# Two-layer block: joint attention, bidirectional state-space mixer, modulated gated feed-forward networks

A Trainium2 kernel in Tile, and a series of changes to it. Each change is traced through the code, then its result is given.

The kernel keeps the latent and context streams transposed on chip and runs a layer with attention and a feed-forward, then a layer with a state-space mixer and a feed-forward. Most matrix products use F32R operands split into a high and a low part, and `mm3` forms three TensorE products in PSUM; later feed-forward tiles use a seven-product scheme over quarter blocks (`up7`). In the two-stream feed-forward, `up` or `up7` makes one hidden tile per `f`, and `flush` sends a finished group of tiles through `down`, scaled by `gate`, into the residual. Meanwhile `side`, a `Background`, steps `ada_dve`, which builds the remaining modulation vectors on VectorE one `[P, 1]` column at a time, and later `sums_of_both`, which prepares block sums on GpSimd. Tile derives waits and slot reuse from the order in which the code is traced, so where each generator step falls among the other calls decides which value a reader gets.

## The inputs

The reference program's inputs, by name, type and shape:

~~~text
x: float32 [1, 512, 1024]
c: float32 [1, 1024]
ctx: float32 [1, 256, 1024]
c_ctx: float32 [1024]
ada_w: float32 [2, 1024, 6144]
ada_b: float32 [2, 6144]
norm_mix_w: float32 [2, 1024]
norm_ffn_w: float32 [2, 1024]
attn_w_qkv: float32 [1, 1024, 1536]
attn_q_norm: float32 [1, 64]
attn_k_norm: float32 [1, 64]
attn_w_o: float32 [1, 1024, 1024]
ssd_w_in: float32 [1, 1024, 6208]
ssd_conv_w: float32 [1, 5, 4096]
ssd_conv_b: float32 [1, 4096]
ssd_dt_bias_f: float32 [1, 8, 4]
ssd_dt_bias_b: float32 [1, 8, 4]
ssd_a_log_f: float32 [1, 8, 4]
ssd_a_log_b: float32 [1, 8, 4]
ssd_d: float32 [1, 8, 4]
ssd_norm_w: float32 [1, 2048]
ssd_w_out: float32 [1, 2048, 1024]
ffn_w_up: float32 [2, 1024, 5632]
ffn_conv_w: float32 [2, 3, 2816]
ffn_conv_b: float32 [2, 2816]
ffn_w_down: float32 [2, 2816, 1024]
~~~

## The kernel

This version passes the check below. Parts that the changes do not touch are left out, as marked.

~~~python
from contextlib import ExitStack
import numpy as np
import concourse.bass as bass
from concourse import mybir
P = 128
F32 = mybir.dt.float32
F32R = mybir.dt.float32r
AF = mybir.ActivationFunctionType
ALU = mybir.AluOpType
AX = mybir.AxisListType
PSUM = bass.MemoryType.PSUM
D = 1024
KT = D // P
L = 512
C = 256
T = L + C
HD = 64
NH = 16
NKV = 4
FF = 2816
NFT = FF // P
EPS = 1e-6
PC = {}
_n = 0
def _col(name, n):
    global _n
    PC[name] = _n
    _n += n
# ... lines 29 to 33 left out
NEARLY = _n
# ... lines 35 to 38 left out
for _i in range(2):
    for _t in range(3):
        _col(f"fw{_i}{_t}", NFT)
    _col(f"fb{_i}", NFT)
for _t in range(5):
    _col(f"sw{_t}", 32)
# ... lines 45 to 49 left out
NPAR = _n
CST_IDENT, CST_BLK, CST_SEL, CST_COS, CST_SIN = 0, 128, 130, 132, 132 + L
NCST = 132 + 2 * L
class Ctx:
    pass
def t3(g, name, dt=F32, n=T):
    return g.t3p.tile([P, n], dt, tag="t3", bufs=g.n3, name=name)
def t4(g, name, dt=F32):
    return g.p.tile([P, 1024], dt, tag="t4", bufs=10, name=name)
def _r(ap):
    return ap.bitcast(F32)
def split(g, src, hi, lo, lo_engine="dve", pin=False):
    nc = g.nc
    keep = g.tc.keep_in_program_order if pin else lambda i: i
    cast = keep(nc.scalar.copy(hi, src))
    eng = nc.vector if lo_engine == "dve" else nc.gpsimd
    keep(eng.tensor_tensor(lo, src, _r(hi), ALU.subtract))
    return cast
def load_w(g, dram, lo_engine="dve", pin=False, after=None):
    st = t4(g, "wst")
    wh = t4(g, "wh", F32R)
    wl = t4(g, "wl", F32R)
    g.nc.sync.dma_start(st, dram)
    cast = split(g, st, wh, wl, lo_engine=lo_engine, pin=pin)
    if after:
        behind(g, cast, after)
    return wh, wl
def mm3(g, w, outs, first, last):
    wh, wl = w
    mm = g.nc.tensor.matmul
    for out, (ah, al) in outs:
        mm(out, wh, ah, start=first, stop=False)
        mm(out, wh, al, start=False, stop=False)
    for out, (ah, al) in outs:
        mm(out, wl, ah, start=False, stop=last)
def ada(g, src, layer, chunks, m0, nm, big=True):
# ... lines 86 to 89 left out
    for k0 in range(0, KT, per):
        n = min(per, KT - k0)
        t = t4(g, "wada") if big else t3(g, "wada")
        t = t[:, : n * cols]
        nc.sync.dma_start(t, src[:, k0 * cols : (k0 + n) * cols])
        st += [t[:, k * cols : (k + 1) * cols] for k in range(n)]
    yield 0
    ps = Bank(g, "ps_ada")
    n = cols // 4
    for k in range(KT):
        for j in range(4):
            nc.tensor.matmul(ps[32 * j : 32 * j + 32, 0:n], g.sc32[:, k, :], st[k][:, j * n : (j + 1) * n],
                             start=k == 0, stop=k == KT - 1)
    tr = g.t3p.tile([P, 512], F32, tag="t2", bufs=6, name="ada_tr")[:, 0:n]
    nc.vector.transpose(tr, ps[:, 0:n])
    yield BREAK
    tr = tr.rearrange("p (a m r) -> p a m r", a=len(chunks), r=32)
    for i, ch in reversed(list(enumerate(chunks))):
        modulation(g, tr[:, i, :, 0:2], layer, ch, m0, nm)
    yield BREAK
def modulation(g, ps, layer, ch, m0, nm, nv=2):
    nc = g.nc
    c0 = PC[f"adab{layer}"] + ch * KT + m0
    md = g.mod[layer][ch][:, m0 : m0 + nm, :nv]
    nc.vector.tensor_tensor(md, ps, g.par[:, c0 : c0 + nm].unsqueeze(2).broadcast_to([P, nm, nv]), ALU.add)
    if ch in (1, 4):
        n0 = PC[("nmix" if ch == 1 else "nffn") + str(layer)] + m0
        nc.vector.scalar_tensor_tensor(g.moda[layer][ch][:, m0 : m0 + nm, :nv], md, 1.0,
                                       g.par[:, n0 : n0 + nm].unsqueeze(2).broadcast_to([P, nm, nv]),
                                       ALU.add, ALU.mult)
def ada_dve(g):
    nc = g.nc
    cb = g.t3p.tile([P, D], F32, name="cb"), raw(g, "cb")
    for v in range(2):
        nc.sync.dma_start(cb[v], g.I["cflat"][:, v * D : (v + 1) * D].broadcast_to([P, D]))
        follow(g, nc.scalar.activation(cb[v], cb[v], AF.Silu))
    for layer, ch, nv in [(0, 5, 2)] + [(1, ch, 2 if ch < 2 else 1) for ch in range(6)]:
        md = g.mod[layer][ch]
        for m in range(KT):
            w = g.t3p.tile([P, D], F32, tag="wada", bufs=2, name="wada")
            nc.sync.dma_start(w, g.I["adaT"][(ch + 1 if layer else 0) * KT + m])
            for v in range(nv):
                junk = w if v == nv - 1 else g.tb[:, 12 * T - D :]
                g.tc.keep_in_program_order(nc.vector.scalar_tensor_tensor(
                    junk, w, 1.0, cb[v], ALU.mult, ALU.mult, accum_out=md[:, m, v : v + 1]))
                yield
        modulation(g, md[:, :, :nv], layer, ch, 0, KT, nv)
        g.pairs_done = (layer, ch) == (1, 1) or g.pairs_done
FAST = range(9, NFT), range(7, NFT)
def raw(g, name):
    return g.t3p.tile([P, 1024], F32, tag="raw", bufs=4, name=name)
class Background:
    def __init__(self, g, often):
        self.g, self.often, self.t, self.i = g, often, iter(()), 0
    def __iter__(self):
        return self
    def __next__(self):
        i, self.i = self.i, self.i + 1
        if i < 50 or i % 2 == 0:
            next(self.often, None)
        for _ in range(2 if self.g.pairs_done else 1):
            next(self.t, None)
    def finish(self):
        for _ in self.often:
            pass
BREAK = object()
class Fill:
    def __init__(self):
        self.q, self.cool, self.left = [], {}, 0.0
    def add(self, gen):
        self.q.append(gen)
    def run(self, us):
        self.left = min(self.left, 0.0) + us
        self.cool = {g: n - 1 for g, n in self.cool.items() if n > 1}
        for g in list(self.q):
            while self.left > 0 and g not in self.cool:
                r = next(g, None)
                if r is None:
                    self.q.remove(g)
                    break
                if r is BREAK:
                    self.cool[g] = 3
# ... lines 172 to 174 left out
    def require(self, gen):
        for _ in gen:
            pass
        if gen in self.q:
            self.q.remove(gen)
    def drain(self):
        for g in self.q:
            for _ in g:
                pass
        self.q = []
def follow(g, bi):
    if g.last_act is not None:
        g.tc.add_manual_dep(bi.ins, g.last_act.ins.name, mybir.DependencyInfo(
            mybir.DependencyClass.NoSync, mybir.DependencyReason.DATA), reason="order of tables")
    g.last_act = bi
def behind(g, bi, other):
    g.tc.add_manual_dep(bi.ins, other.ins.name, mybir.DependencyInfo(
        mybir.DependencyClass.NoSync, mybir.DependencyReason.DATA), reason="kept behind")
def ln_exp(g):
    follow(g, g.nc.scalar.preload_act_table_set("natural_log_exp_and_others"))
def rstd_rows(g, sq, n, cols, width, name, bank):
# ... lines 196 to 205 left out
    small = lambda nm: g.p.tile([P, nt * c], F32, tag="rst", bufs=8, name=nm)
# ... lines 207 to 231 left out
def parts(x, a=0, b=1 << 30):
    x = x if isinstance(x, list) else [x]
    out, c = [], 0
    for ap in x:
        n = ap.shape[-1]
        lo, hi = max(a, c), min(b, c + n)
        if lo < hi:
            out.append((ap[:, lo - c : hi - c], lo - a, hi - a))
        c += n
    return out
def wide(g, m):
    return tuple(g.hb[:, (2 * m + i) * T : (2 * m + i + 1) * T] for i in range(2))
def both(g, m):
    return tuple(tuple(t[:, a:b] for t in wide(g, m)) for a, b in ((0, L), (L, T)))
def single(g, m):
    return tuple(g.hb[:, (2 * m + i) * L : (2 * m + i + 1) * L] for i in range(2))
def modulated(g, hl, x, rs, a, b, layer, ca, cb, v, m, pool=False, also=iter(())):
    nc = g.nc
    n = b - a
    t = t3(g, "ht", n=n)
    for ap, c0, c1 in parts(x[m], a, b):
        nc.vector.scalar_tensor_tensor(t[:, c0:c1], ap, g.moda[layer][ca][:, m, v : v + 1], rs[:, c0:c1],
                                       ALU.mult, ALU.mult)
    bias = g.mod[layer][cb][:, m, v : v + 1]
    hi, lo = (h[:, a:b] for h in hl)
    if pool:
        nc.scalar.activation(t, t, AF.Identity, bias=bias)
        nc.scalar.copy(hi, t)
        nc.gpsimd.tensor_tensor(lo, t, _r(hi), ALU.subtract)
        return
    nc.scalar.activation(hi, t, AF.Identity, bias=bias)
    next(also, None)
    nc.vector.scalar_tensor_tensor(lo, t, bias, _r(hi), ALU.add, ALU.subtract)
SEGS = {1: [(1, 0, C)], 0: [(0, 0, L // 2), (0, L // 2, L)]}
def ending(streams):
    return [s for i in reversed(range(len(streams))) for s in SEGS[i]]
def S(g, name):
    return g.ps.tile([P, 1024], F32, tag="S", bufs=2, name=name)
def Bank(g, name):
    return g.ps.tile([P, 512], F32, tag="B", bufs=4, name=name)
class Norm:
    def __init__(self, g, layer, ca, cb, streams, name):
        self.g, self.a, self.name, self.streams = g, (layer, ca, cb), name, streams
        self.h = list(zip(*(both(g, m) for m in range(KT)))) if len(streams) > 1 else [[single(g, m) for m in range(KT)]]
        self.acc = {}
    def sq(self, seg, x, m):
# ... lines 278 to 286 left out
        if m == 7:
            nc.vector.tensor_tensor(acc, acc, self.acc[seg, 0], ALU.add)
        (nc.vector if m == 7 else nc.gpsimd).tensor_tensor(acc, acc, sq, ALU.add)
    def gen(self, seg, x, lag=2):
        i, a, b = seg
# ... lines 292 to 303 left out
def gemm_in(g, tiles, h, off, segs):
    for run in segs:
        for ps, w in tiles:
            for k in range(KT):
                ks = slice(k * P, (k + 1) * P)
                mm3(g, (w[0][:, ks], w[1][:, ks]),
                    [(ps[:, off[i] + a : off[i] + b], tuple(t[:, a:b] for t in h[i][k])) for i, a, b in run],
                    k == 0, k == KT - 1)
                yield
def firsts(g, *units):
    return [load_w(g, u) for u in units]
def first_tiles(g, ws, norm, bg):
    ends = ending(norm.streams)
    tiles = [(S(g, "ps_first"), w) for w in ws]
    for _ in gemm_in(g, tiles, norm.h, (0, L), [[s] for s in ends]):
        next(bg, None)
    for _ in bg:
        pass
    return [ps for ps, _ in tiles]
def attention(g, fill, X, late):
# ... lines 324 to 326 left out
    t2 = lambda name, dt=F32: g.t3p.tile([P, 512], dt, tag="t2", bufs=6, name=name)
    hl, hc = zip(*(both(g, m) for m in range(KT)))
    for ch in (3, 4, 5):
        g.mod[1][ch] = g.p.tile([P, KT, 2], F32, name=f"mod1{ch}")
# ... lines 331 to 333 left out
    ET = mybir.EngineType
# ... lines 335 to 340 left out
    def slab_tile(name):
        if not spare:
            return t3(g, name, F32R)
        tag, bufs, n = spare.pop(0)
        return g.t3p.tile([P, n], F32R, tag=tag, bufs=bufs, name=name)[:, :W6]
    def slab():
        k = len(slabs)
        slabs.append(None)
        st = t4(g, "wst")[:, :W6]
        nc.sync.dma_start(st, I["wslab"][k])
        yield
        slabs[k] = hi, lo = slab_tile("wsh"), slab_tile("wsl")
# ... lines 353 to 360 left out
    next(loads[0])
    nc.sync.dma_start(g.cst[:, CST_BLK:], I["cst"][:, CST_BLK:CST_COS])
    for m in range(1, 5):
        next(mods[m])
        next(loads[m])
        if m == 2:
            for a in range(0, KT, 4):
                nc.sync.dma_start(X[:, a : a + 4, L:], I["ctxT"][a * P : (a + 4) * P].rearrange("(k p) t -> p k t", p=P))
    nc.sync.dma_start(g.par[:, NEARLY:], I["par"][:, NEARLY:])
    warm = Bk("warm")
    def warmth(n, c=1):
        for _ in range(n):
            nc.tensor.matmul(warm[:, : c * P], g.ones, g.ones.unsqueeze(1).broadcast_to([P, c, P]), start=True, stop=True)
# ... lines 374 to 430 left out
    g.qn8 = g.const.tile([P, 1], F32, name="qn8")
# ... lines 432 to 434 left out
    def k_step(m, j, out, h):
        wh, wl = (w[:, j * P : (j + 1) * P] for w in slabs[m])
        if m == j == 0 and h is hl:
            nc.tensor.matmul(out, wh, h[m][0], start=True, stop=False)
            nc.tensor.matmul(out, wl, h[m][0], start=False, stop=False)
            for hf in halves:
                nc.tensor.matmul(out[:, hf], wh, h[m][1][:, hf], start=False, stop=False)
            return
        mm3(g, (wh, wl), [(out, h[m])], m == 0, m == KT - 1)
    for m in range(KT):
# ... lines 445 to 451 left out
        for j in range(6):
            if m + 1 < KT and j == (0 if m else 1):
                next(mods[m + 1])
            k_step(m, j, pl[j], hl)
            if m + 1 < KT:
                if j == 0:
                    next(loads[m + 1])
                if j == 1:
                    next(mods[m + 1])
                    modulated(g, hl[m + 1], xs[0], rsl, 0, L, 0, 1, 0, 0, m + 1, also=loads[m + 1])
            if m in (1, 2) and j == 2:
                sqc = sqc if m > 1 else t3(g, "sqc", n=C)
                for a in range(4 * m - 4, 4 * m):
# ... lines 465 to 468 left out
            if m == j == 3:
                norm = rstd_rows(g, sqc, C, g.ones[:, :1], D, "a", Bk)
                next(norm)
            if m >= 4 and j == 1:
                for a in (2 * m - 8, 2 * m - 7):
                    modulated(g, hc[a], xs[1], rsc, 0, C, 0, 1, 0, 1, a, pool=True)
    for _ in mods:
        next(_, None)
    man.__exit__(None, None, None)
    nc.sync.dma_start(g.cs, I["cst"][:, CST_COS:])
    raw = [t3(g, f"raw{j}") for j in range(6)]
    for j in range(6):
        nc.scalar.copy(raw[j][:, :L], pl[j])
    wv = []
    vt = [g.t3p.tile([P, NKV * HD], F32, name=f"v{t}") for t in range(T // P)]
    def values():
        for t in range(T // P):
            h, c0 = (hl, t * P) if t < 4 else (hc, t * P - L)
            ps = Bk("ps_v")
            for k in range(KT):
                w = tuple(w[:, (k % 4) * 256 : (k % 4 + 1) * 256] for w in wv[k // 4])
                ah, al = (a[:, c0 : c0 + P] for a in h[k])
                for i, (s, mv) in enumerate(((ah, w[0]), (ah, w[1]), (al, w[0]))):
                    nc.tensor.matmul(ps[:, :256], s, mv, start=k == 0 and i == 0, stop=k == KT - 1 and i == 2)
                yield 0.32
            nc.scalar.copy(vt[t], ps[:, :256])
    def normed(qs, gain, eng):
# ... lines 496 to 499 left out
        for b in range(4):
            nc.sync.dma_start(sw[32 * (b ^ 1) : 32 * (b ^ 1) + 32], qs[32 * b : 32 * b + 32, :L])
        eng.tensor_tensor(qs[:, :L], qs[:, :L], g.cos, ALU.mult)
        eng.tensor_tensor(sw, sw, g.sin, ALU.mult)
# ... lines 504 to 510 left out
    def keys(j, qs, eng):
        yield from normed(qs, kn, eng)
        nat = t3(g, f"kh{j}", F32R), t3(g, f"kl{j}", F32R)
        swp = t3(g, f"khs{j}", F32R), t3(g, f"kls{j}", F32R)
        split(g, qs, *nat)
        for a, b in zip(swp, nat):
            for e in range(2):
                nc.sync.dma_start(_r(a)[S64[e]], _r(b)[S64[1 - e]])
        k2[2 * j], k2[2 * j + 1] = (nat, swp), (swp, nat)
        yield 0
# ... lines 521 to 523 left out
    def qproj(p):
        st = t4(g, "wst")
        nc.sync.dma_start(st, I["wq"][p - 4])
        yield
        w = t4(g, "wh", F32R), t4(g, "wl", F32R)
# ... lines 529 to 541 left out
    def queries(p, eng):
        qs = qraw[p]
        yield from normed(qs, g.qn8, eng)
        qprep[p] = t3(g, "qh", F32R), t3(g, "ql", F32R)
        cast = split(g, qs, *qprep[p])
        if p == 7:
            behind(g, cast, exps[-1])
        yield 0
    onesr = g.const.tile([P, P], F32R, name="onesr")
    nc.scalar.copy(onesr, g.ones)
    id2 = g.const.tile([P, HD], F32, name="id2")
    for h in S64:
        nc.gpsimd.tensor_copy(id2[h], g.ident[h, h])
    small = lambda name, dt=F32: g.p.tile([P, 2, T // P], dt, tag="mx", bufs=4, name=name)
    class Pair:
        def __init__(self, p):
            self.p, self.kv = p, p // 2
            self.todo = []
        def maxima(self):
            qh, kh = qprep[self.p][0], [h for h, _ in k2[self.kv]]
            lat, ctx, mz = small("ma"), small("mb"), small("mz")
            def scores(ts, k0, n, out):
                ps = Sb("ps_m")
                for i, t in enumerate(ts):
                    for e in range(2):
                        nc.tensor.matmul(ps[:, 512 * e + n * i : 512 * e + n * i + n], qh[S64[e], t * P : (t + 1) * P],
                                         kh[e][S64[e], k0 : k0 + n], start=True, stop=True)
                nc.vector.reduce_max(out[:, :, ts[0] : ts[-1] + 1], ps.rearrange("p (e t k) -> p e t k", e=2, k=n),
                                     axis=AX.X, negate=True)
# ... lines 571 to 573 left out
            for t in (0, 2):
# ... lines 575 to 579 left out
                if t:
# ... lines 581 to 584 left out
                    self.diag = g.t3p.tile([P, T], F32R, tag="mrow", bufs=2, name=f"diag{self.p}")
# ... lines 586 to 590 left out
        def steps(self):
            (qh, ql), kk = qprep[self.p], k2[self.kv]
            po = acc = None
            o = g.t3p.tile([P, T], F32, tag="o", bufs=2, name=f"o{self.p}")
            def values(po, pr, t, off, n, first, last):
                v = vt[t][:, self.kv * HD : (self.kv + 1) * HD]
                for e in range(2):
                    nc.tensor.matmul(po[S64[e], :n], v, pr[:, 512 * e + off : 512 * e + off + n], start=first, stop=last)
# ... lines 599 to 608 left out
            def later_lat(po, pr, t, acc):
                values(po, pr, t, 0, L, t == 0, t == 5)
                if t == 5:
                    final(po, Bk("ps_sum"), acc, o[:, :L])
            def later_ctx(pr, acc):
                pc = Bk("ps_oc")
                for t in range(2):
                    values(pc, pr, 4 + t, C * t, C, t == 0, t == 1)
                final(pc[:, :C], pc[:, C:], acc, o[:, L:])
                if self.p < 6:
                    nc.sync.dma_start(odram[self.p], o)
            prev = None
            for t in range(7):
                ps, pr = Sb("ps_s"), g.t3p.tile([P, 1024], F32, tag="pr", bufs=3, name="pr")
# ... lines 623 to 633 left out
                elif t == 1:
                    acc = g.t3p.tile([P, 1024], F32, tag="acc", bufs=1, name="acc")
# ... lines 636 to 657 left out
    for gen in early:
        for _ in gen:
            next(vals)
            next(vals)
    qgen = {p: queries(p, nc.gpsimd) for p in range(1, 8)}
    kgen = keys(1, raw[3], nc.gpsimd)
    g.oT = []
    odram = [g.dp.tile([P, T], F32, name=f"odram{p}") for p in range(6)]
    od, wos = {}, []
    def ofetch(p):
        od[p] = t3(g, f"od{p}")
        nc.sync.dma_start(od[p], odram[p])
    def osplit(p):
        hl_, hc_ = both(g, p)
        o = od.pop(p) if p < 6 else g.o[p]
        for a, b, h in ((0, L, hl_), (L, T, hc_)):
            behind(g, split(g, o[:, a:b], *h), exps[-1])
        g.oT.append((hl_, hc_))
# ... lines 676 to 727 left out
    for p in range(NH // 2):
# ... lines 729 to 731 left out
        for t, todo in enumerate(pairs[p].steps()):
# ... lines 733 to 736 left out
            if p < 6:
# ... lines 738 to 745 left out
                continue
            if p == 6 and t < 5:
                if t < 4:
                    ofetch(t + 1)
                osplit(t)
                wos.append(load_w(g, I["w_o"][t * P : (t + 1) * P], after=exps[-1]))
            if p == 6 and t == 2:
                late(wos[:3], (0, 1, 2))
            if p == 6 and t == 4:
                late(wos[3:], (3, 4))
            if p == 7 and t == 2:
                ofetch(5)
            if p == 7 and t == 3:
                osplit(5)
                osplit(6)
            if p == 6 and t < 3:
                spread(1.9)
                if t == 2:
# ... lines 764 to 772 left out
def down(g, ws, acts, gate, streams, x, order, norm=None, ms=range(KT), side=iter(()), lead=False):
    nc = g.nc
    bg = iter(())
    def products(m, ps, ks):
        cols = slice(m * P, (m + 1) * P)
        for i, a, b, o in ps:
            for k in ks:
                wh, wl = ws[k]
                mm3(g, (wh[:, cols], wl[:, cols]), [(o, tuple(t[:, a:b] for t in acts[k][i]))],
                    k == 0, k == len(ws) - 1)
    tiles = lambda group: [(i, a, b, Bank(g, f"ps_d{i}")[:, : b - a]) for i, a, b in group]
    ready = {}
    for n, group in enumerate(order):
        for m in ms:
            if lead and n == 0:
                if m % 4 == 0:
                    for j in range(m, m + 4):
# ... lines 790 to 809 left out
def ffn(g, layer, streams, x, h, first, nxt=None, side=iter(()), after=()):
    nc, I = g.nc, g.I
    ns = len(streams)
    tot = sum(n for n, _ in streams)
    off = [0, L]
    cw = [g.par[:, PC[f"fw{layer}{t}"] : PC[f"fw{layer}{t}"] + NFT] for t in range(3)]
    cb = g.par[:, PC[f"fb{layer}"] : PC[f"fb{layer}"] + NFT]
    whole = [[(i, 0, n) for i, (n, _) in enumerate(streams)]]
    def gemm(t):
        if t % NFT == 0:
            ps = first[t // NFT]
        else:
            w = load_w(g, I["wup"][layer, t], after=g.root if t % NFT == 1 else None)
            if t % NFT == 1:
                out = []
                for i in range(ns):
                    ps = Bank(g, "ps_up1")
                    for _ in gemm_in(g, [(ps, w)], h, (0, 0), [[s] for s in whole[0] if s[0] == i]):
                        pass
                    out.append((ps, [i]))
                return [(ps[:, : streams[i][0]], off[i], off[i] + streams[i][0], i) for ps, (i,) in out]
            ps = S(g, "ps_up")
            for _ in gemm_in(g, [(ps, w)], h, off, [[s] for s in whole[0]]):
                pass
        return [(ps[:, :tot], 0, tot, None)]
    def hidden():
        gap = 48 * (ns - 1)
        pair = [g.t3p.tile([P, (tot + gap + 63) // 64 * 64], F32R, tag="hd", bufs=6 if nxt else 9, name=nm)
                for nm in ("hdh", "hdl")]
        return [tuple(t[:, off[i] + i * gap : off[i] + streams[i][0] + i * gap] for t in pair) for i in range(ns)]
    def up(f):
        pg = gemm(f)
        cv = t3(g, "cv", n=tot)
        w0, w1, w2 = (c[:, f : f + 1] for c in cw)
        for ps, a, b, _ in pg:
            nc.scalar.activation(cv[:, a:b], ps, AF.Identity, scale=w1, bias=cb[:, f : f + 1])
        for i in range(ns):
            a, b = off[i], off[i] + streams[i][0]
            ps, o = next((ps, o) for ps, o, e, j in pg if j in (None, i))
            nc.vector.scalar_tensor_tensor(cv[:, a + 1 : b], ps[:, a - o : b - o - 1], w0, cv[:, a + 1 : b], ALU.mult, ALU.add)
            nc.vector.scalar_tensor_tensor(cv[:, a : b - 1], ps[:, a - o + 1 : b - o], w2, cv[:, a : b - 1], ALU.mult, ALU.add)
        follow(g, nc.scalar.activation(cv, cv, AF.Silu))
        some = (3, 3, 3, 3, 1, 3)[f] if ns > 1 and f < 6 else 1
        for _ in range(some):
            next(side, None)
        pu = gemm(NFT + f)
        for _ in range(some):
            next(side, None)
        ahead(f + 1)
        hd = t3(g, "hd", n=tot)
        for ps, a, b, _ in pu:
            nc.vector.tensor_tensor(hd[:, a:b], cv[:, a:b], ps, ALU.mult)
        hls = hidden()
        for i in range(ns):
            split(g, hd[:, off[i] : off[i] + streams[i][0]], *hls[i])
        return hls
    half = tot // 2
    x_, y_ = slice(0, half), slice(half, tot)
    fast = FAST[layer]
    mats = [wide(g, k) if ns > 1 else h[0][k] for k in range(KT)]
    cut = lambda pairs, s: [tuple(t[:, s] for t in pair) for pair in pairs]
    K2 = KT // 2
    B = {"11": cut(mats[:K2], x_), "21": cut(mats[K2:], x_), "22": cut(mats[K2:], y_), "t": [[], [], [], []]}
    def sums_of_h():
        for k in range(K2):
            (ah, al), (bh, bl) = h[0][k], h[0][k + K2]
            a, b = t3(g, "ha", n=L), t3(g, "hb", n=L)
            for o, hi, lo in ((a, ah, al), (b, bh, bl)):
                nc.vector.tensor_tensor(o, _r(hi), _r(lo), ALU.add)
            t12, t34 = t3(g, "t12", n=L), t3(g, "t34", n=L)
            nc.vector.tensor_tensor(t12[:, x_], a[:, x_], a[:, y_], ALU.subtract)
            nc.vector.tensor_tensor(t34[:, x_], b[:, y_], a[:, y_], ALU.subtract)
            nc.vector.scalar_tensor_tensor(t12[:, y_], b[:, y_], -1.0, t12[:, x_], ALU.mult, ALU.subtract)
            nc.vector.scalar_tensor_tensor(t34[:, y_], t12[:, y_], -1.0, b[:, x_], ALU.mult, ALU.subtract)
            for i, t in enumerate((t12, t34)):
                pair = single(g, KT + k) if i else tuple(g.t3p.tile([P, L], F32R, tag="T", bufs=KT, name=nm)
# ... lines 886 to 890 left out
    def sums_of_both():
        op = lambda o, u, v, f=ALU.subtract: nc.gpsimd.tensor_tensor(o, u, v, f)
        for k in range(K2):
            while k and not g.pairs_done:
                yield
            (ah, al), (bh, bl) = mats[k], mats[k + K2]
# ... lines 897 to 907 left out
            for i, src in enumerate((by, ay, bx)):
                c0 = (3 * k + i) * tot
                assert c0 + tot <= 12 * T - D or g.pairs_done
                hi, lo = (g.tb[:, c0 + j * half : c0 + (j + 1) * half] for j in range(2))
                nc.gpsimd.tensor_copy(hi, src)
                op(lo, src, _r(hi))
                B["t"][i + 1].append((hi, lo))
                yield
    def last_sums():
        for k in range(K2):
            (xh, xl), (yh, yl) = (tuple(t[:, c] for t in mats[k]) for c in (x_, y_))
            t = t3(g, "ha")
            u, v = t[:, x_], t[:, y_]
            nc.vector.tensor_tensor(u, _r(xh), _r(yh), ALU.subtract)
            nc.vector.tensor_tensor(v, _r(xl), _r(yl), ALU.subtract)
            nc.vector.tensor_tensor(u, u, v, ALU.add)
            split(g, u, yh, yl)
            B["t"][0].append((yh, yl))
    sums = {}
    def ahead(f):
        if f not in fast:
            return
        x, y = slice(0, 512), slice(512, 1024)
        a, b = (raw(g, "raw") if ns > 1 else t4(g, "raw") for _ in range(2))
        nc.gpsimd.dma_start(b, I["wup"][layer, f])
        nc.gpsimd.dma_start(a, I["wup"][layer, NFT + f])
        add = lambda o, u, v: nc.gpsimd.tensor_tensor(o, u, v, ALU.add)
        add(b[:, y], b[:, x], b[:, y])
        add(b[:, x], a[:, x], b[:, x])
# ... lines 937 to 939 left out
    def weights7(f):
# ... lines 941 to 943 left out
        if f == fast[0]:
            g.t3p.tile([P, 16], F32, name="shift")
        for tag, bufs, src in (("wa", 8, None), ("wa", 8, sums[f][0]), ("wb", 4, sums[f][1])):
            if src is None:
                src = t4(g, "wst")
                nc.sync.dma_start(src, I["wup"][layer, NFT + f])
            pair = tuple(g.t3p.tile([P, 1024], F32R, tag=tag, bufs=bufs, name=nm) for nm in ("wh", "wl"))
            split(g, src, *pair)
            w.append(pair)
        st = t4(g, "wst")[:, x]
        nc.sync.dma_start(st, I["wup"][layer, f, :, 512:])
        a22 = g.t3p.tile([P, 1024], F32R, tag="wc", bufs=2, name="wh")
        split(g, st, a22[:, x], a22[:, y])
# ... lines 957 to 959 left out
    def quarters(f):
        d1, d2 = sums.pop(f)
        made = {}
        def quarter(name):
            if name not in made:
                if name == "11":
                    st = t4(g, "wst")
                    nc.sync.dma_start(st, I["wup"][layer, NFT + f])
                    made["1"] = st
                elif name == "22":
                    st = t4(g, "wst")[:, :512]
                    nc.sync.dma_start(st, I["wup"][layer, f, :, 512:])
                src = {"11": lambda: st[:, :512], "12": lambda: made["1"][:, 512:], "22": lambda: st,
                       "s3": lambda: d1[:, :512], "s1": lambda: d1[:, 512:],
# ... lines 974 to 979 left out
    def product(out, w, moving, first):
        mm = nc.tensor.matmul
        wh, wl = w
        for k, (ah, al) in enumerate(moving):
            ks = slice(k * P, (k + 1) * P)
            for i, (u, v) in enumerate(((wh, ah), (wh, al), (wl, ah))):
                mm(out, u[:, ks], v, start=first and k == i == 0, stop=k == K2 - 1 and i == 2,
                   skip_group_check=not first)
    def up7(f, prev, last=False):
        w = quarters(f) if ns > 1 else weights7(f)
        ps = S(g, "ps_up")
        a, b, c = ps[:, :half], Bank(g, "ps_up2")[:, :half], ps[:, 512 : 512 + half]
        G, U = t3(g, "cg", n=tot), t3(g, "hd", n=tot)
        def second():
            product(b, w("12"), B["21"], True)
            nc.vector.tensor_tensor(U[:, x_], U[:, x_], b, ALU.add)
        def fourth():
            product(a, w("22"), B["t"][3], False)
            nc.scalar.activation(G[:, x_], a, AF.Identity, scale=-1.0)
        def third():
            product(c, w("s4"), B["22"], False)
            nc.vector.tensor_tensor(U[:, y_], U[:, y_], c, ALU.add)
        def taps():
            cv = t3(g, "cv", n=tot)
            w0, w1, w2 = (t[:, f : f + 1] for t in cw)
            nc.scalar.activation(cv, G, AF.Identity, scale=w1, bias=cb[:, f : f + 1])
            for i in range(ns):
                o, e = off[i], off[i] + streams[i][0]
                nc.vector.scalar_tensor_tensor(cv[:, o + 1 : e], G[:, o : e - 1], w0, cv[:, o + 1 : e], ALU.mult, ALU.add)
# ... lines 1009 to 1011 left out
        def finish(cv):
            nc.vector.tensor_tensor(U, U, cv, ALU.mult)
            acts[f] = hidden()
            for i, pair in enumerate(acts[f]):
                split(g, U[:, off[i] : off[i] + streams[i][0]], *pair)
        product(a, w("11"), B["11"], True)
        nc.scalar.copy(U[:, x_], a)
        product(c, w("s1"), B["t"][0], True)
        if not last:
            next(prev, None)
        product(a, w("s2"), B["t"][1], False)
        nc.scalar.copy(U[:, y_], a)
        next(prev, None)
        ahead(f + 1)
        if not last:
            second()
        product(a, w("s3"), B["t"][2], False)
        nc.scalar.copy(G[:, y_], a)
        nc.vector.scalar_tensor_tensor(G[:, y_], c, -1.0, G[:, y_], ALU.mult, ALU.subtract)
        if last:
            next(prev, None)
            fourth()
            cv = taps()
            second()
            third()
            finish(cv)
            return iter(())
        def tail():
            fourth()
            yield
            third()
            finish(taps())
            yield
        return tail()
    gate = g.mod[layer][5]
    segs, f = [], 0
    for n in [2] * 9 + [1, 3] if nxt else [2] * 11:
        segs.append(range(f, f + n))
        f += n
    acts, pend, wf = {}, None, []
    def flush(fs, order, norm=None, after=None, side=side, lead=False):
        ws = [load_w(g, I["wdown"][layer, f * P : (f + 1) * P]) for f in fs]
        if after:
            wf.extend(firsts(g, *after))
        return down(g, ws, [acts.pop(f) for f in fs], gate, streams, x, order, norm, side=side, lead=lead)
    tail = iter(())
    tsums = sums_of_h()
    for fs in segs:
        for j, f in enumerate(fs):
            if nxt and f == 4:
                side.t = sums_of_both()
            if f not in fast:
                acts[f] = up(f)
            else:
                tail = up7(f, tail, last=bool(nxt) and f == NFT - 1)
                if nxt:
                    for _ in range(2):
                        next(side)
            if not nxt and 0 < f < 5:
                next(tsums)
            if nxt and f == fast[0] - 1:
                assert g.pairs_done
                for _ in side.t:
                    pass
                last_sums()
            if j == 0 and pend and (nxt or f < NFT - 2):
                flush(pend, whole)
        if not nxt and f == NFT - 1:
            flush(pend, whole, side=tail)
        pend = fs
    if nxt:
        side.finish()
        g.phn.close()
        g.t3p, g.n3 = g.phn.enter_context(g.tc.tile_pool(name="pn", bufs=1)), 18
        ln_exp(g)
    return flush(pend, [[s] for s in ending(streams)], nxt, after, lead=bool(nxt)), wf
def ssd(g, x, norm, wf, bg, close):
    nc, I, tc = g.nc, g.I, g.tc
# ... lines 1090 to 1093 left out
    pool = lambda n, **k: ph.enter_context(tc.tile_pool(name=n, bufs=1, **k))
    dp = pool("dram", space=bass.MemoryType.DRAM)
    xd = dp.tile([D, L], F32, name="xd")
    for m in range(KT):
        nc.sync.dma_start(xd[m * P : (m + 1) * P], x[0][m])
    close()
    g.xp = g.pool("px")
    g.t3p, g.n3 = pool("pt"), 9
    TW = L + 2 + C
    t3 = lambda g, nm, dt=F32: g.t3p.tile([P, TW], dt, tag="t3", bufs=g.n3, name=nm)
    t2 = lambda nm, dt=F32, n=512: g.t3p.tile([P, n], dt, tag="t2", bufs=31, name=nm)
    small = lambda nm, shape: g.t3p.tile(shape, F32, name=nm)
    tok = lambda t: slice(t * P + (2 if t >= 4 else 0), (t + 1) * P + (2 if t >= 4 else 0))
    def gemm(w, streams):
        ps = S(g, "ps_in")
        for _ in gemm_in(g, [(ps, w)], h, (0, L), [[(i, 0, (L, C)[i])] for i in streams]):
            pass
        return ps
# ... lines 1112 to 1116 left out
    TH = T // 2
# ... lines 1118 to 1143 left out
    ad, ead = dp.tile([H2, L], F32, name="ad"), dp.tile([H2, L], F32, name="ead")
    for dst, src in ((ad, acs), (ead, la)):
        nc.sync.dma_start(dst[:, :TH], src[:H2])
        nc.sync.dma_start(dst[:, TH:], src[H2:, : L - TH])
    raws = [small(f"raw{i}", [P, TW + 4]) for i in range(2)]
    for r in raws:
# ... lines 1150 to 1153 left out
    def conv(ps, j, both, cv):
# ... lines 1155 to 1161 left out
        for tap in (0, 1, 3, 4):
            i = nc.vector.scalar_tensor_tensor(cv, raw[:, tap : tap + n], par(f"sw{tap}", j), cv, ALU.mult, ALU.add)
            while late:
                g.tc.add_manual_dep(i.ins, late.pop().ins.name, mybir.DependencyInfo(
# ... lines 1166 to 1170 left out
    def inproj(gi):
        G = Group()
        ld = lambda i: load_w(g, I["win"][6 * gi + i], after=g.root if gi == 0 and i <= 3 else None)
        G.x = []
        for j in range(2):
# ... lines 1176 to 1193 left out
    def core(gi, G):
        xt = g.t3p.tile([P, nt, 256], F32, tag="xt", bufs=1, name="xt")
# ... lines 1196 to 1209 left out
        def weighted(d, t0, t1):
            w = t3(g, "xw")[:, : (t1 - t0) * 256].rearrange("p (t r q) -> p t r q", r=4, q=HD)
            h0 = d * 32 + 4 * gi
            nc.vector.tensor_tensor(w, xt[:, t0:t1].rearrange("p t (r q) -> p t r q", q=HD),
                                    dw[:, t0:t1, h0 : h0 + 4].unsqueeze(3).broadcast_to([P, t1 - t0, 4, HD]), ALU.mult)
            return {t: w[:, t - t0].rearrange("p r q -> p (r q)") for t in range(t0, t1)}
        st = []
        def state(i, xw):
# ... lines 1218 to 1226 left out
            else:
                nc.gpsimd.tensor_tensor(hn.rearrange("p (d r q) -> p d r q", d=2, r=4),
                                        st[-1].rearrange("p (d r q) -> p d r q", d=2, r=4),
                                        dec[:, i, :, 4 * gi : 4 * gi + 4].unsqueeze(3).broadcast_to([P, 2, 4, HD]),
# ... lines 1231 to 1243 left out
        W = []
        for r in range(4):
            hd = 4 * gi + r
            E = []
            for d in range(2):
                row = d * 32 + hd
                e = t2("E")
                nc.sync.dma_start(e, ad[row : row + 1, :].broadcast_to([P, L]))
                nc.gpsimd.affine_select(c4(e), c4(e), pattern=[[0, 4], [1 - 2 * d, P]], compare_op=ALU.is_ge,
                                        fill=-1e30, base=0, channel_multiplier=2 * d - 1)
                for c in range(4):
# ... lines 1255 to 1258 left out
                if d:
                    nc.gpsimd.tensor_tensor(c4(e), c4(e), dtT[:, :4, row : row + 1].broadcast_to([P, 4, P]), ALU.mult)
                E.append(e)
            nc.vector.tensor_tensor(E[0], E[0], E[1], ALU.add)
# ... lines 1263 to 1269 left out
        for pr in range(2):
            ec = []
            for d in range(2):
                e = t2("ec")
                for k in range(2):
                    row = d * 32 + 4 * gi + 2 * pr + k
                    nc.sync.dma_start(e[64 * k : 64 * k + 64], ead[row : row + 1, :].broadcast_to([64, L]))
                ec.append(e)
            for d in range(2):
# ... lines 1279 to 1284 left out
                late.append(nc.vector.tensor_tensor(ec[d], ec[d], po, ALU.mult))
            nc.gpsimd.tensor_tensor(ec[0], ec[0], ec[1], ALU.add)
            py = Bank(g, "ps_y")
            for c in range(4):
# ... lines 1289 to 1301 left out
            else:
                nc.gpsimd.tensor_tensor(acc[0], acc[0], sq, ALU.add)
            gated.append(G.z[pr])
            yield
    prev = iter(())
    for gi in range(8):
        i = -1
        for G in inproj(gi):
# ... lines 1310 to 1313 left out
            if i == 0:
                next(prev, None)
            if gi == 0 and i == 3:
                nt = T // P
                acsT, dtT = small("acsT", [P, nt, H2]), small("dtT", [P, nt, H2])
# ... lines 1319 to 1350 left out
    xn = [g.xp.tile([P, L], F32, name=f"x{m}") for m in range(KT)]
    for m in range(KT):
        nc.sync.dma_start(xn[m], xd[m * P : (m + 1) * P])
    ys = []
    def ysplit():
        j = len(ys)
        w = par("snw", j)
        hi, lo = single(g, j) if j < 12 else (t2("yh", F32R), t2("yl", F32R))
        nc.scalar.activation(hi, gated[j], AF.Identity, scale=w)
        nc.vector.scalar_tensor_tensor(lo, gated[j], w, _r(hi), ALU.mult, ALU.subtract)
        ys.append((hi, lo))
    gate = g.mod[1][2]
    rs = t2("rsy")
    def add_out(m, ps, a, b):
        t = t2("wot")
        nc.vector.scalar_tensor_tensor(t[:, a:b], ps, gate[:, m, 0:1], rs[:, a:b], ALU.mult, ALU.mult)
        for ap, c0, c1 in parts(xn[m], a, b):
            nc.vector.tensor_tensor(ap, ap, t[:, a + c0 : a + c1], ALU.add)
    po = [S(g, "ps_wo") for _ in range(2)]
    pm = [po[i // 2][:, (i % 2) * 512 : (i % 2) * 512 + L] for i in range(4)]
    def m_tile(m, ws, ps, a, b, ks, bg=iter(())):
        for k in ks:
            c0 = (k % 8) * P
            mm3(g, tuple(w[:, c0 : c0 + P] for w in ws[k // 8]), [(ps, tuple(t[:, a:b] for t in ys[k]))],
                k == 0, k == 15)
            if k % 2:
                next(bg, None)
# ... lines 1378 to 1397 left out
    for i in range(4):
        add_out(i, pm[i], 0, L)
    nxt = Norm(g, 1, 4, 3, [(L, 0)], "f1")
    for m in range(4):
        for seg in SEGS[0]:
# ... lines 1403 to 1427 left out
def body(nc, tc, I, out, dbg=None):
# ... lines 1429 to 1432 left out
    pool = g.pool = lambda n, st=es, **k: st.enter_context(tc.tile_pool(name=n, bufs=1, **k))
# ... lines 1434 to 1436 left out
    X = pool("x", phx).tile([P, KT, T], F32, name="X")
# ... lines 1438 to 1440 left out
    cst = g.cst = g.const.tile([P, CST_COS], F32, name="cst")
    g.cs = g.t3p.tile([P, 2 * L], F32, name="cs")
    g.cos, g.sin = g.cs[:, :L], g.cs[:, L:]
    g.par = g.const.tile([P, NPAR], F32, name="par")
# ... lines 1445 to 1449 left out
    g.ones = g.const.tile([P, P], F32, name="ones")
# ... lines 1451 to 1453 left out
    g.eps = g.const.tile([P, 1], F32, name="eps")
    nc.vector.memset(g.eps, EPS)
    g.sc32 = g.const.tile([P, KT, 32], F32, name="sc32")
# ... lines 1457 to 1459 left out
    g.mod = [[g.const.tile([P, KT, 2], F32, name=f"mod{i}{c}") for c in range(3 if i else 6)] + [None] * (3 * i)
             for i in range(2)]
    g.moda = [{c: g.const.tile([P, KT, 2], F32, name=f"moda{i}{c}") for c in (1, 4)} for i in range(2)]
# ... lines 1463 to 1467 left out
    def project(fs, ws):
        for i in range(2):
            for m in range(KT):
                down(g, ws, [g.oT[f] for f in fs], g.mod[0][2], streams, x, [[(i, 0, streams[i][0])]], ms=[m])
                yield 3 * len(fs) * streams[i][0] / 2400
    def late(ws, fs):
        fill.add(project(fs, ws))
    g.silu = g.p.tile([P, 2 * KT], F32, name="silu")
    g.hb = g.p.tile([P, 24 * L], F32R, name="hb")
# ... lines 1477 to 1489 left out
    g.tb = pool("pt7", g.phn).tile([P, 12 * T], F32R, name="tb")
    def dump():
        for m in range(KT):
            for i in range(2):
                nc.sync.dma_start(out[m * P : (m + 1) * P, i * L : i * L + streams[i][0]], x[i][m])
        return g.phn.close(), phf.close(), phx.close(), es.close()
# ... lines 1496 to 1501 left out
    def close():
        g.phn.close()
        phf.close()
        phx.close()
# ... lines 1506 to 1508 left out
    g.t3p.tile([P, 16], F32, name="shift0")
# ... lines 1510 to 1516 left out
def host(inputs):
    f = {k: np.asarray(v) for k, v in inputs.items()}
    ct = np.ascontiguousarray
    def tilesM(w):
        return ct(w.reshape(KT, P, -1, P).transpose(2, 1, 0, 3)).reshape(-1, P, KT * P)
    par = np.zeros((P, NPAR), np.float32)
    def put(name, v):
        v = np.ascontiguousarray(v).reshape(-1, P).T
        par[:, PC[name] : PC[name] + v.shape[1]] = v
# ... lines 1526 to 1537 left out
    for nm, key in (("alog", "ssd_a_log"), ("dtb", "ssd_dt_bias")):
        par[:, PC[nm]] = np.tile(np.concatenate([f[key + "_f"][0].reshape(-1), f[key + "_b"][0].reshape(-1)]), 2)
# ... lines 1540 to 1546 left out
    par[:, PC["qn"]] = np.tile(f["attn_q_norm"][0][perm], 2)
    par[:, PC["kn"]] = np.tile(f["attn_k_norm"][0][perm], 2)
# ... lines 1549 to 1563 left out
    cst[:, CST_COS : CST_COS + L] = np.tile(cos, (4, 1))
# ... lines 1565 to 1583 left out
def kernel(**inputs):
# ... lines 1585 to 1589 left out
    aps = {
        k[3:]: nc.dram_tensor(k, a.shape, mybir.dt.from_np(a.dtype), kind="ExternalInput").ap()
        for k, a in arrays.items()
    }
    out = nc.dram_tensor("out_dram", (D, L), F32, kind="ExternalOutput").ap()
# ... lines 1595 to 1599 left out
~~~

## The check

Each version is built for the chip and then run in the instruction-level simulator with its race detector on. The run must end, and the outputs must be finite and agree with the reference within bounds. A version can fail by a data race (a PSUM bank conflict among them), a semaphore race, a deadlock, NaN or inf, wrong values, a read of memory that it has not written, or a refusal by the build. The simulator fills memory that was never written with NaN and refuses most reads of bytes that still belong to an earlier tile. Tile gives a tile its slot at its first write; tiles of one tag take their slots in the order in which the code first writes them, while other ready work may be reordered; a deadlock over slots is found when the kernel is built.

## Change 1, to the kernel above

~~~diff
--- before.py
+++ after.py
@@ -127,7 +127,7 @@
         md = g.mod[layer][ch]
         for m in range(KT):
             w = g.t3p.tile([P, D], F32, tag="wada", bufs=2, name="wada")
-            nc.sync.dma_start(w, g.I["adaT"][(ch + 1 if layer else 0) * KT + m])
+            (nc.sync if nv == 2 else nc.gpsimd).dma_start(w, g.I["adaT"][(ch + 1 if layer else 0) * KT + m])
             for v in range(nv):
                 junk = w if v == nv - 1 else g.tb[:, 12 * T - D :]
                 g.tc.keep_in_program_order(nc.vector.scalar_tensor_tensor(
@@ -1045,7 +1045,7 @@
         return tail()
     gate = g.mod[layer][5]
     segs, f = [], 0
-    for n in [2] * 9 + [1, 3] if nxt else [2] * 11:
+    for n in [1] + [2] * 9 + [3] if nxt else [2] * 11:
         segs.append(range(f, f + n))
         f += n
     acts, pend, wf = {}, None, []
~~~

The change issues `ada_dve`'s single-vector `wada` loads from `nc.gpsimd` instead of `nc.sync`, and moves the one-tile group of the `nxt` feed-forward from next-to-last to first. Two things are to be checked: whether `g.mod[0][5]` is complete, `modulation` included, before the first `flush` reads it as `gate`, and whether the six `hd` slots cover every pair in `acts` under the new grouping.

`ada_dve` starts with `(0, 5, 2)`: 8 `m` times 2 `v`, one `yield` after each `accum_out`. The 16 columns take 16 steps, and `modulation`, which adds the `adab0` parameters in place, runs on step 17. `Background` takes one step per draw while `i < 50`, and `up` draws `some`, here 3, twice. With the first group one tile long, `j == 0 and pend` holds at `f` equal to 1, after `up(0)` and `up(1)`: 12 draws. Dependencies follow traced order, so `down` at `m` of 0 takes bare dot products as `gate`, and the `modulation` traced afterwards has to wait for that read. Rows 6 and 7 are left to steps taken through the `side` that `flush` hands on.

`hidden()` takes two of the six `"hd"` slots per `f`. A pending group of two plus the current tile makes three pairs, and the closing group 19 to 21 also makes three, after 17 and 18 are popped. The slots suffice. The gate does not: tile 0's product is scaled, at `m` of 0 at least, without the `adab0` term.

Verdict: it gives wrong values.

Result: the version gave wrong values.

~~~text
output 0 (1, 512, 1024): relative error 2.399e-02 (under 2e-2 is asked for); farthest at (0, 0, 32): 43.74571228027344 for 53.41147994995117
~~~

## Change 2, to the kernel above

~~~diff
--- before.py
+++ after.py
@@ -127,7 +127,7 @@
         md = g.mod[layer][ch]
         for m in range(KT):
             w = g.t3p.tile([P, D], F32, tag="wada", bufs=2, name="wada")
-            nc.sync.dma_start(w, g.I["adaT"][(ch + 1 if layer else 0) * KT + m])
+            (nc.sync if nv == 2 else nc.gpsimd).dma_start(w, g.I["adaT"][(ch + 1 if layer else 0) * KT + m])
             for v in range(nv):
                 junk = w if v == nv - 1 else g.tb[:, 12 * T - D :]
                 g.tc.keep_in_program_order(nc.vector.scalar_tensor_tensor(
@@ -849,7 +849,7 @@
             nc.vector.scalar_tensor_tensor(cv[:, a + 1 : b], ps[:, a - o : b - o - 1], w0, cv[:, a + 1 : b], ALU.mult, ALU.add)
             nc.vector.scalar_tensor_tensor(cv[:, a : b - 1], ps[:, a - o + 1 : b - o], w2, cv[:, a : b - 1], ALU.mult, ALU.add)
         follow(g, nc.scalar.activation(cv, cv, AF.Silu))
-        some = (3, 3, 3, 3, 1, 3)[f] if ns > 1 and f < 6 else 1
+        some = (2, 2, 2, 3)[f] if ns > 1 and f < 4 else 1
         for _ in range(some):
             next(side, None)
         pu = gemm(NFT + f)
~~~

The change issues `ada_dve`'s single-vector `wada` loads from `nc.gpsimd`, and lowers `some`, the number of `side` steps drawn around the early two-stream `up` tiles. Two things are to be checked: whether `g.pairs_done` is set by the assert at `f == fast[0] - 1`, and whether `ada_dve` has finished `g.mod[0][5]` before the `flush` at `f` equal to 2 reads it as `gate`.

`g.pairs_done` turns true when `(1, 1)` ends: three vectors of 16 steps, so on draw 49. `up` draws twice `some`: 4, 4, 4, 6, then 2 for each of `f` 4 to 8, which is 28. `flush` also hands `side` to `down` at `f` of 2, 4 and 6, 24 passes over `m`; one step in each makes 52. The assert tests only this flag, at `f` equal to 8, after the first read of `g.mod[0][5]`.

`g.mod[0][5]` is the first vector `ada_dve` builds. Its 16 columns come from draws 1 to 16, and `modulation(g, md[:, :, :nv], layer, ch, 0, KT, nv)` adds `adab0` on draw 17. The first group is `f` 0 and 1, so `flush` is called at `f` equal to 2, after three calls of `up` with `some` of 2: 12 draws. At that point rows 0 to 5 hold raw `accum_out` sums. The first reads in `down` are traced ahead of `modulation`, whose write must wait for them. The first output tiles of both hidden tiles are therefore scaled by a gate lacking its bias.

Verdict: it gives wrong values.

Result: the version gave wrong values.

~~~text
output 0 (1, 512, 1024): relative error 3.208e-02 (under 2e-2 is asked for); farthest at (0, 0, 32): 41.99104309082031 for 53.41147994995117
~~~

## Change 3, to the kernel above

~~~diff
--- before.py
+++ after.py
@@ -127,7 +127,7 @@
         md = g.mod[layer][ch]
         for m in range(KT):
             w = g.t3p.tile([P, D], F32, tag="wada", bufs=2, name="wada")
-            nc.sync.dma_start(w, g.I["adaT"][(ch + 1 if layer else 0) * KT + m])
+            (nc.sync if nv == 2 else nc.gpsimd).dma_start(w, g.I["adaT"][(ch + 1 if layer else 0) * KT + m])
             for v in range(nv):
                 junk = w if v == nv - 1 else g.tb[:, 12 * T - D :]
                 g.tc.keep_in_program_order(nc.vector.scalar_tensor_tensor(
~~~

The change issues the `wada` weight loads of `ada_dve` from `nc.gpsimd` where `nv` is 1, and leaves those with `nv` of 2 on `nc.sync`. Two things are to be checked: whether each load into a reused `wada` slot waits for the earlier tile's `scalar_tensor_tensor`, and whether the gpsimd queue, shared with `sums_of_both` and `ahead`, forms no cyclic wait with the pinned vector instructions.

`w` has tag `"wada"` and `bufs=2`. For `nv` of 1 the only `v` is `nv - 1`, so `junk` is `w`: one `scalar_tensor_tensor` reads the tile and overwrites it. The load two `m` later takes that slot when the tile is released, and the release depends on every accessor, whichever queue issues the load. At the switch from `(1, 1)` to `(1, 2)` the slots hold `m` 6 and 7, each freed by its `v` of 1 instruction. In the other direction the vector instruction waits for the load to complete; the Trainium skill's DMA page says all 16 engines post to the semaphore on a GpSimd-issued DMA. Each reuse is ordered.

The pinned instruction for `m` waits on load `m`, which waits on the instruction for `m - 2`, earlier in vector order. `ahead` refills the `raw` slots of tile `f - 1` only after both `next(prev, None)` calls have traced their readers, the `raw` slot of `cb[1]` is last read in `(1, 1)`, before the assert on `g.pairs_done`, and `sums_of_both` reads `mats`, made earlier. Every wait points to something traced before it, and an instruction is placed only after those it depends on, so no circle closes.

Verdict: it passes the check.

Result: the version passed the check.
